# A change to a kernel

A Trainium2 kernel in raw Bass. Each change is traced through the code before it is run; then its result is given, and at the end why.

## The inputs

From the reference program:

~~~python
D_MODEL = 1024
BATCH = 1
SEQ = 128
DEPTH = 4
DEC_BATCH = 1
DEC_SEQ = 512
PAST_LEN = 128
GRID_W = 64
N_MIXERS = 3
N_FNET_LAYERS = (DEPTH + 2) // N_MIXERS
N_POOL_LAYERS = (DEPTH + 1) // N_MIXERS
N_MLA_LAYERS = DEPTH // N_MIXERS
N_FOURIER_GROUPS = 4
FOURIER_GROUP = D_MODEL // N_FOURIER_GROUPS
POOL_WINDOWS = (2, 4, 8, 16)
N_POOL_GROUPS = len(POOL_WINDOWS)
POOL_GROUP = D_MODEL // N_POOL_GROUPS
N_HEADS = 8
QK_NOPE = 128
QK_ROPE = 64
V_HEAD = 128
Q_RANK = 768
KV_RANK = 512
ROPE_AXIS = QK_ROPE // 2
ROPE_BASE = 10000.0
Q_BLOCK = 128
SM_SCALE = (QK_NOPE + QK_ROPE) ** -0.5
D_FF = 2816
CONV_W = 3
N_MOD = 6
EPS = 1e-6
kernel_name = 'hybrid_fnet_pool_mla_diffusion_step'
_drawn_inputs = setup_inputs
def setup_inputs(seed: int = 0) -> dict:
    key = jax.random.key(seed)
    ks = jax.random.split(key, 24)
    def nrm(k, shape, scale):
        return jax.random.normal(k, shape, jnp.float32) * scale
    D = D_MODEL
    return {
        'x_prompt': nrm(ks[0], (BATCH, SEQ, D), 1.0),
        'x_sample': nrm(ks[1], (DEC_BATCH, DEC_SEQ, D), 1.0),
        'cache_ckv': nrm(ks[2], (DEC_BATCH, N_MLA_LAYERS, PAST_LEN, KV_RANK), 1.0),
        'cache_kpe': nrm(ks[3], (DEC_BATCH, N_MLA_LAYERS, PAST_LEN, QK_ROPE), 1.0),
        'c': nrm(ks[4], (DEC_BATCH, D), 1.0),
        'c_ctx': nrm(ks[5], (D,), 1.0),
        'w_ada': nrm(ks[6], (DEPTH, D, N_MOD * D), D ** -0.5),
        'b_ada': nrm(ks[7], (DEPTH, N_MOD * D), 0.02),
        'w_fnet': nrm(ks[8], (N_FNET_LAYERS, D, D), D ** -0.5),
        'w_pool': nrm(ks[9], (N_POOL_LAYERS, N_POOL_GROUPS, POOL_GROUP, POOL_GROUP), POOL_GROUP ** -0.5),
        'pool_scale': 1.0 + nrm(ks[10], (N_POOL_LAYERS, D), 0.1),
        'w_dq': nrm(ks[11], (N_MLA_LAYERS, D, Q_RANK), D ** -0.5),
        'g_q': 1.0 + nrm(ks[12], (N_MLA_LAYERS, Q_RANK), 0.1),
        'w_uq': nrm(ks[13], (N_MLA_LAYERS, Q_RANK, N_HEADS * (QK_NOPE + QK_ROPE)), Q_RANK ** -0.5),
        'w_dkv': nrm(ks[14], (N_MLA_LAYERS, D, KV_RANK + QK_ROPE), D ** -0.5),
        'g_kv': 1.0 + nrm(ks[15], (N_MLA_LAYERS, KV_RANK), 0.1),
        'w_ukv': nrm(ks[16], (N_MLA_LAYERS, KV_RANK, N_HEADS * (QK_NOPE + V_HEAD)), KV_RANK ** -0.5),
        'w_o': nrm(ks[17], (N_MLA_LAYERS, N_HEADS * V_HEAD, D), (N_HEADS * V_HEAD) ** -0.5),
        'w_ffn_in': nrm(ks[18], (DEPTH, D, 2 * D_FF), D ** -0.5),
        'w_ffn_conv': nrm(ks[19], (DEPTH, CONV_W, 2 * D_FF), CONV_W ** -0.5),
        'b_ffn_conv': nrm(ks[20], (DEPTH, 2 * D_FF), 0.02),
        'w_ffn_out': nrm(ks[21], (DEPTH, D_FF, D), D_FF ** -0.5),
        'g_final': 1.0 + nrm(ks[22], (D,), 0.1),
    }
def setup_inputs(seed=0):
    import zlib
    import numpy as np
    out = dict(_drawn_inputs(seed))
    spreads = {}
    factors = {'cache_ckv': 4.129, 'cache_kpe': 7.408, 'g_q': 8.0, 'b_ffn_conv': 2.903}
    for name, (base, spread) in spreads.items():
        noise = np.random.default_rng([zlib.crc32(name.encode()), seed]).standard_normal(out[name].shape)
        drawn = base * np.exp(spread * noise) if base else spread * noise
        out[name] = __import__('jax').numpy.asarray(drawn.astype(out[name].dtype))
    for name, factor in factors.items():
        out[name] = (out[name] * factor).astype(out[name].dtype)
    return out
~~~

## The kernel

This version passes the check below. Parts that the changes do not touch are left out, as marked.

~~~python
from contextlib import ExitStack
import concourse.bass as bass
import numpy as np
from concourse import mybir
P = 128
D = 1024
KC = D // P
CTX, LAT, PAST = 128, 512, 128
GAP = 2
LAT0 = CTX + GAP
LAT1 = LAT0 + LAT
W = LAT1 + GAP
HALF = W // 2
DEPTH = 4
N_MOD = 6
MODS = N_MOD * KC
D_FF = 2816
# ... lines 18 to 23 stand in the diff
SM_SCALE = (NOPE + ROPE) ** -0.5
EPS = 1e-6
UNIT = 1024
SLOTS = 4
KEYS = LAT1 + PAST
KW = KEYS + GAP
KHALF = KW // 2
NK = LAT + PAST
SHALF = NK // 2
KTILES = NK // P
PADW = 8 + CTX + 8 + LAT + 8
PC, PL = 8, 8 + CTX + 8
MIXERS = ["fnet", "pool", "mla", "fnet"]
SH1, SC1, G1, SH2, SC2, G2 = (KC * i for i in range(N_MOD))
CHAN_AT, CTX_AT, SEQ_AT = 0, 2 * GROUP, 2 * GROUP + 130
CTX_COS, CTX_SIN = CTX // 2 + 2, CTX // 2
SEQ_COS, SEQ_SIN = LAT // 2 + 2, LAT // 2
# ... lines 41 to 44 left out
LATENT_SIZES = [UNIT] * RC + [UNIT // 2] * 2 + [UNIT] * QC
HEAD_SIZES = [RC * P, QC * P, QC * P, RC * 2 * VH, RC * P, QC * P]
T_RESULTS = [[10, 12, 14, 18, 20], [22, 24, 26, 28, 30]]
O_RESULTS = [[11, 13, 15, 19, 21], [23, 25, 27, 29, 31]]
K_RESULTS, QPE_RESULT, Q_RESULTS, ROTATION = [0, 16], 1, [2, 17], 3
V_RESULT = 4
# ... lines 51 to 57 stand in the diff
MLA_TAIL = [[2, 3, 4, 5, 6, 7], [7, 2, 3, 4, 5, 6]]
STEPS = {KC: {1: (0,), 2: (1, 2), 3: (3, 4), 4: (5,), 5: (6,), 6: (7, 8)}, 6: {1: (0, 1), 2: (2, 3, 4), 3: (5, 6), 4: (7,), 5: (8,)}}
STAGE1_ORDER = [(0, 0), (0, 1), (1, 0), (1, 1), (0, 2), (0, 3), (0, 4), (1, 2), (1, 3), (1, 4)]
EARLY_STAGE1 = 4
def layer_loads(layer):
# ... lines 63 to 74 left out
WIDE = 32
# ... lines 76 to 90 left out
FIRST_PE = [u for kind, u in FIRST_UNITS if kind == "pe"]
FIRST_DVE = [u for kind, u in FIRST_UNITS if kind == "dve"]
FIRST_MODS = G2
assert N_FIRST % SLOTS == 0 and len(FIRST_PE) + len(FIRST_DVE) == FIRST_MODS
def first_place(kind, i):
    return FIRST_UNITS.index((kind, i))
def fnet_units():
    return [("table", j) for j in range(TABLE_UNITS)] + [("nyquist", 0)] + [("fold", m) for m in range(KC)]
def fnet_place(kind):
    return [u for u, (k, i) in enumerate(fnet_units()) if k == kind]
# ... lines 101 to 120 left out
def build_backbone(nc, a):
    f32, f32r = mybir.dt.float32, mybir.dt.float32r
# ... lines 123 to 127 left out
    with ExitStack() as ctx:
# ... lines 129 to 131 left out
        def place(name, shape, dt=f32, offset=None):
            size = 4 * int(np.prod(shape[1:]))
            where = at[0] if offset is None else offset
            if offset is None:
                at[0] += size
            assert where + size <= nc.sbuf_usable_end, name
            return nc.alloc_sbuf_tensor_at(name, shape, dt, offset=where, align_bytes=4)
# ... lines 139 to 142 left out
        token_hi, token_lo = (place(f"token_{n}", [P, 5, D], f32r, h_at + 4 * KC * W * p) for p, n in enumerate(("hi", "lo")))
# ... lines 144 to 148 left out
        nyquist_raw = place("nyquist_raw", [P, UNIT], f32, rows_at)
        first_products = [place(f"first_products{z}", [P, UNIT], f32, rows_at + 12 * W + 4 * UNIT * z) for z in range(2)]
        mod = place("mod", [P, 2, MODS, 2])
        b_ada = place("b_ada", [P, 2, MODS, 2])
# ... lines 153 to 162 stand in the diff
        token_sum, token_rstd = place("token_sum", [P, 5]), place("token_rstd", [P, 5])
        zero_freq = place("zero_freq", [P, 2, KC])
        top, negtop, total, inverse = (place(n, [P, 2]) for n in ("top", "negtop", "total", "inverse"))
        g_at = at[0]
        g_hi, g_lo = place("g_hi", [P, 8, W], f32r), place("g_lo", [P, 8, W], f32r)
        freq = [place(f"freq{p}", [P, 5, D], f32r, g_at + 20 * D * p) for p in range(2)]
        cq_hi = place("cq_hi", [P, QC, W], f32r, g_at)
        cq_lo = place("cq_lo", [P, QC, W], f32r, g_at + 4 * QC * W)
        cache = place("cache", [P, RC + 1, PAST], f32, g_at)
        tail = g_at + 8 * QC * W
        ckv_raw = place("ckv_raw", [P, RC, W], f32, tail)
        q_hi, q_lo = place("q_hi", [P, W], f32r, tail), place("q_lo", [P, W], f32r, tail + 4 * W)
        pt_hi = place("pt_hi", [P, KTILES, P], f32r, tail + 8 * W)
        pt_lo = place("pt_lo", [P, KTILES, P], f32r, tail + 8 * W + 4 * NK)
        e_at = at[0]
        conv = [place(f"conv{j}", [P, W + 2], f32, e_at + 4 * (W + 2) * j) for j in range(2)]
        gated = place("gated", [P, W], f32, e_at + 8 * (W + 2))
# ... lines 180 to 186 stand in the diff
        y = place("y", [P, KC, W], f32, h_at)
        ckv_hi, ckv_lo = place("ckv_hi", [P, RC, KW], f32r), place("ckv_lo", [P, RC, KW], f32r)
        kpe_hi, kpe_lo = place("kpe_hi", [P, KW], f32r), place("kpe_lo", [P, KW], f32r)
        v_at = at[0]
# ... lines 191 to 193 left out
        cq_raw = place("cq_raw", [P, QC, W], f32, v_at)
        kpe_raw, kpe_cos, kpe_sin = (place(f"kpe_{n}", [P, W], f32, v_at + 4 * W * (QC + j))
                                     for j, n in enumerate(("raw", "cos", "sin")))
# ... lines 197 to 205 left out
        res_ffn.append([place(f"res_ffn4{p}", [P, 6 * P], f32r, e_at + 24 * P * p) for p in range(2)])
        res_ffn.append([place(f"res_ffn5{p}", [P, 6 * P], f32r, products_at + 24 * P * p) for p in range(2)])
        res_mla = [[place(f"res_mla{i}{p}", [P, UNIT], f32r, e_at + 4 * UNIT * (2 * i + p)) for p in range(2)]
# ... lines 209 to 211 left out
        assert tables_at + 16 * UNIT <= products_at and e_at + 40 * UNIT <= at[0] - 8 * D
# ... lines 213 to 228 left out
        table_loaded = sem("table_loaded")
# ... lines 230 to 262 left out
        h_full = sem("h_full")
# ... lines 264 to 267 left out
        pool_step = sem("pool_step")
        pooled_full = sem("pooled_full")
# ... lines 270 to 292 left out
        CXS, LTS = slice(0, CTX), slice(LAT0, LAT1)
        def table_pieces():
            out = []
            for at_ in range(0, TABLE_COLS, UNIT):
                end = min(at_ + UNIT, TABLE_COLS)
                out.append((tables[0][:, at_:end], tables[1][:, at_:end], end - at_))
            return out
        def strip(i, size=512):
# ... lines 301 to 307 left out
        def spectrum_pieces(c):
            bank = token_bank(c)
            return [(slice(first, last), bank[:, part, first - EVEN_COLS * part:last - EVEN_COLS * part], z)
                    for part, first, last, z in ((0, 0, SEQ_COS, 1), (0, SEQ_COS, EVEN_COLS, 0),
                                                 (1, EVEN_COLS, EVEN_COLS + SEQ_SIN, 1), (1, EVEN_COLS + SEQ_SIN, W, 0))]
        def seq_table(p, t, odd):
            at_ = SEQ_AT + t * (SEQ_COS + SEQ_SIN)
            return tables[p][:, at_ + SEQ_COS:at_ + SEQ_COS + SEQ_SIN] if odd else tables[p][:, at_:at_ + SEQ_COS]
# ... lines 316 to 362 left out
        def _(pool):
            n = Counts()
            def cut(slot, split, hi, lo, raw_size, pieces=1):
                pool.wait_ge(weights_hi, split + 1)
                step = raw_size // pieces
                for first in range(0, raw_size, step):
                    cols = slice(first, first + step)
                    done = nc.gpsimd.tensor_tensor(lo[:, cols], raw[slot][:, cols], hi[:, cols].bitcast(f32), ALU.subtract)
# ... lines 371 to 373 left out
            def pooling():
                def scale_x(c):
                    nc.gpsimd.tensor_tensor(row(XN[c % 4]), x[:, c, :], row(RSTD), ALU.mult).then_inc(xn_ready, 1)
                def pooled_lo(c):
                    pool.wait_ge(h_rounded, n.chunk + c + 1)
                    for to, cols in ((CXS, slice(PC, PC + CTX)), (LTS, slice(PL, PL + LAT))):
                        done = nc.gpsimd.tensor_tensor(h_lo[:, c, to], window[c % 2][:, cols],
                                                       h_hi[:, c, to].bitcast(f32), ALU.subtract)
# ... lines 382 to 398 left out
            def project_last(kn):
                for j, (hi, lo) in enumerate(resident(kn)):
                    if j >= 2:
                        cut((n.unit + j) % SLOTS, n.split + j, hi, lo, kn * P)
# ... lines 403 to 406 left out
            def ffn(layer):
                n.chunk += 2 * KC
                n.stat += 2
                for part, (_, count) in enumerate(PARTS):
# ... lines 411 to 429 left out
            def first_fnet():
                for j, (hi, lo, size) in enumerate(table_pieces()):
                    if j:
                        cut(first_place("table", j) % SLOTS, n.split + j, hi, lo, size)
                pool.wait_ge(weights_hi, n.split + TABLE_UNITS + 1)
                nc.gpsimd.tensor_tensor(w_nyq[1][:], nyquist_raw[:], w_nyq[0][:].bitcast(f32), ALU.subtract
# ... lines 436 to 480 left out
        def _(pe):
# ... lines 482 to 513 left out
            def late_start(kn, ready, ready_from, first, second, before_second):
# ... lines 515 to 523 left out
                first(kn - 1).then_inc(result_ready, 1)
# ... lines 525 to 619 left out
            def ffn(layer):
# ... lines 621 to 627 left out
                first = [n.unit + u for u in (0, 1, gap, gap + 1)]
                lhs = lambda j, k: [w[:, k * P:(k + 1) * P] for w in ahead[j]]
                for part, (_, count) in enumerate(PARTS):
# ... lines 631 to 638 left out
                    if part == 0:
                        first_tiles([acc[0], acc[1], sacc[1]], lhs, first[:3], skewed)
                        wait_unit(first[3])
# ... lines 642 to 747 left out
            def fnet():
# ... lines 749 to 752 left out
                for i, (pair, t) in enumerate(STAGE1_ORDER):
                    first = 0 if t == 0 else LAT0 + P * (t - 1)
# ... lines 755 to 769 left out
                for j in range(FOLDED):
# ... lines 771 to 775 left out
                    at_ = GROUP * (j % (GROUPS + 1)) if not odd else GROUP * (j - GROUPS - 1) + P
# ... lines 777 to 810 left out
            def latents():
# ... lines 812 to 822 left out
                unit_product(bank_halves(r - n.result), u + 1, 4, h_of, first=False, k0=4).then_inc(result_ready, 1)
                r, u = r + 1, u + 2
                for m in range(QC):
# ... lines 826 to 832 left out
                    if m == 1:
                        pe.wait_ge(result_taken, n.result + RC)
# ... lines 835 to 839 left out
            def attention():
                with pe.Fori(0, 2) as i:
                    for h2 in range(2):
# ... lines 843 to 859 left out
                        def values(t):
                            p = accumulator(V_RESULT + t)
                            first = [0, LAT0, LAT0 + P, LAT0 + 2 * P, LAT0 + 3 * P, LAT1][t]
# ... lines 863 to 904 left out
                        if h2 == 0:
                            pe.wait_ge(cached, 2)
                            pe.wait_ge(latent_ready, 1 + RC)
# ... lines 908 to 955 left out
        def _(act):
            n = Counts()
            def round_unit(slot, use, hi, size, free=None):
# ... lines 959 to 961 left out
                nc.scalar.activation(hi, raw[slot][:, 0:size], ACT.Copy).then_inc(weights_hi, 1)
# ... lines 963 to 990 left out
            def pool_norm(layer, target):
                for c in range(KC):
                    act.wait_ge(xn_ready, n.chunk + c + 1)
                    if c >= 2:
                        act.wait_ge(pooled_full, c - 1)
# ... lines 996 to 1003 left out
            def square(source):
                nc.scalar.activation(row(SQ), source, ACT.Square).then_inc(squared, 1)
# ... lines 1006 to 1089 left out
            def table(u, j):
                hi, _, size = table_pieces()[j]
# ... lines 1092 to 1164 left out
            def first_fnet():
# ... lines 1166 to 1178 left out
                def first_table(j):
                    u = first_place("table", j)
                    hi, _, size = table_pieces()[j]
                    round_unit(u % SLOTS, u // SLOTS + 1, hi, size)
# ... lines 1183 to 1200 left out
                for c in range(KC):
                    act.wait_ge(result_ready, c + 1)
                    act.wait_ge(mods_taken, c // 2 + 1)
                    for cols, source, z in spectrum_pieces(c):
                        done = nc.scalar.activation(g_hi[:, c, cols], source, ACT.Copy, scale=mod[:, 0, SC1 + c, z:z + 1])
# ... lines 1206 to 1208 left out
                    if c == 2:
                        for dst, name in ((ident, "ident"), (ones, "ones"), (perm, "perm"), (gains, "gains")):
# ... lines 1211 to 1216 left out
                for i, j in enumerate(C_ORDER):
# ... lines 1218 to 1271 left out
            def pool_mix(layer):
# ... lines 1273 to 1275 left out
                def round_pooled(c):
                    act.wait_ge(pooled_full, c + 1)
                    for to, cols in ((CXS, slice(PC, PC + CTX)), (LTS, slice(PL, PL + LAT))):
# ... lines 1279 to 1292 left out
            def mla(layer):
                root_half(1)
                norm_half(layer, SH1, SC1, 1)
                act.wait_ge(table_loaded, TABLES_MLA)
                nc.scalar.activation(ckv_hi[:, :, LAT1:KEYS], cache[:, 0:RC, :], ACT.Copy)
                nc.scalar.activation(kpe_hi[:, LAT1:KEYS], cache[:, RC, :], ACT.Copy).then_inc(cache_rounded, 1)
                act.wait_ge(h_ready, n.chunk)
                act.dma_start(rows[:, 5:7, :], a["rope"]).then_inc(table_loaded, 16)
# ... lines 1301 to 1309 left out
                for m in range(RC):
# ... lines 1311 to 1322 left out
                for m in range(RC):
# ... lines 1324 to 1328 left out
                for m in range(2, QC):
# ... lines 1330 to 1333 left out
                for m in range(QC):
                    act.wait_ge(latent_normed, RC + m + 1)
                    nc.scalar.activation(cq_hi[:, m, :], cq_raw[:, m, :], ACT.Copy).then_inc(latent_rounded, 1)
                act.wait_ge(stored, 32)
                act.wait_ge(latent_ready, 1 + RC + QC)
# ... lines 1339 to 1352 left out
            def attend(i, h2):
                r = n.result + 64 * i + 32 * h2
                s = n.score + 20 * i + 10 * h2
                def ring(j, free):
                    at_ = 6 * h2 + j
                    round_ring(at_ % SLOTS, n.unit // SLOTS + 3 * i + at_ // SLOTS + 1, free,
# ... lines 1359 to 1422 left out
            nc.scalar.preload_act_table(ACT.Silu)
            act.wait_ge(setup_done, 1)
            act.wait_ge(first_loaded, FIRST_LOADS)
            nc.scalar.activation(cond_columns[:], cond_columns[:], ACT.Silu).then_inc(cond_ready, 1)
            load_layer(0)
# ... lines 1428 to 1435 stand in the diff
                    modulated(layer)
                    {"fnet": fnet, "pool": pool_mix, "mla": mla}[kind](layer)
                else:
                    first_fnet()
# ... lines 1440 to 1450 left out
        def _(dve):
# ... lines 1452 to 1461 left out
            def lo_part(ready, hi, lo, full, inc, rounded=h_rounded):
                dve.wait_ge(rounded, ready)
                nc.vector.tensor_tensor(lo, full, hi.bitcast(f32), ALU.subtract).then_inc(inc, 1)
# ... lines 1465 to 1470 left out
            def scale_half(layer, scale, b, c):
                for z, cols in PIECES[b]:
                    done = nc.vector.scalar_tensor_tensor(row(XN[c % 4])[:, cols], x[:, c, cols],
                                                          mod[:, layer % 2, scale + c, z:z + 1], row(RSTD)[:, cols],
                                                          ALU.mult, ALU.mult)
                done.then_inc(xn_ready, 1)
            def norm_step(layer, shift, scale, b, c):
# ... lines 1478 to 1481 left out
                if c:
                    dve.wait_ge(xn_ready, n.chunk + c)
                    dve.wait_ge(h_rounded, n.chunk + c)
                    for z, cols in PIECES[b]:
                        done = nc.vector.scalar_tensor_tensor(h_lo[:, c - 1, cols], row(XN[(c - 1) % 4])[:, cols],
                                                              mod[:, layer % 2, shift + c - 1, z:z + 1],
                                                              h_hi[:, c - 1, cols].bitcast(f32), ALU.add, ALU.subtract)
# ... lines 1489 to 1493 left out
            def clear_gaps():
                for h in (h_hi, h_lo):
                    for first in (CTX, LAT1):
                        nc.vector.memset(h[:, :, first:first + GAP].bitcast(f32), 0.0)
# ... lines 1498 to 1502 left out
            def take(r, rounded, pieces):
                dve.wait_ge(result_rounded, rounded)
                for lo, hi, src in pieces:
                    done = nc.vector.tensor_tensor(lo, src, hi.bitcast(f32), ALU.subtract)
# ... lines 1507 to 1511 left out
            def project_last(kn, gate, norm=None, final=False):
# ... lines 1513 to 1518 left out
                def update_half(m, i, b):
                    dve.wait_ge(result_ready, N + head + i + 1)
                    for z, cols in PIECES[b]:
                        first = cols.start - SPANS[b].start
                        done = nc.vector.scalar_tensor_tensor(
                            x[:, m, cols], half_bank(i)[:, first:first + cols.stop - cols.start], gate(m)(z),
                            x[:, m, cols], ALU.mult, ALU.add)
# ... lines 1526 to 1531 left out
                for i, m in enumerate(tail[0]):
                    update_half(m, i, 0)
                    add_half(i, 0)
                for i, m in enumerate(tail[1]):
# ... lines 1536 to 1549 left out
            def output(c, b):
                nc.vector.scalar_tensor_tensor(y[:, c, SPANS[b]], x[:, c, SPANS[b]], g_final[:, c:c + 1],
                                               row(RSTD)[:, SPANS[b]], ALU.mult, ALU.mult).then_inc(y_ready, 1)
            def project_with_units(gate, layer, more):
                first = n.ada
                for j, units in enumerate(EXTRA_TURNS[more]):
                    if more == 4:
                        update_x(j, j, gate(j), j % 2, False)
                    for _ in range(units):
                        u = n.unit + EXTRA_PLACES[more][n.ada - first]
# ... lines 1560 to 1563 left out
                n.unit += n.ada - first
            def update_folded(layer, m, base):
# ... lines 1566 to 1568 left out
                spans = ((0, 0, CTX, SEQ_COS, SEQ_SIN), (1, LAT0, LAT, 0, 0))
                def add(to, src, gate):
                    return nc.vector.scalar_tensor_tensor(to, src, gate, to, ALU.mult, ALU.add)
# ... lines 1572 to 1583 left out
            def update_x(c, j, gate, pair, squares):
                dve.wait_ge(result_ready, n.result + j + 1)
                for cond_, x0, x1, bank, p0 in ((0, 0, CTX, 0, 0), (1, LAT0, HALF, 0, LAT0), (1, HALF, LAT1, 1, 0)):
                    xs = x[:, ds(c, 1), x0:x1].rearrange("p o t -> p (o t)")
                    done = nc.vector.scalar_tensor_tensor(xs, acc[pair][:, bank, p0:p0 + x1 - x0], gate(cond_), xs,
                                                          ALU.mult, ALU.add)
# ... lines 1590 to 1598 left out
            def modulate(layer, index, slot, use, count, buffer=None):
# ... lines 1600 to 1602 left out
                for z, signal in enumerate((ada_summed, unit_done[slot])):
                    nc.vector.scalar_tensor_tensor(
                        out[z][:], raw[slot][:], 1.0, cond[:, z, :], ALU.mult, ALU.mult,
                        accum_out=mod[:, layer % 2, ds(index, 1), z:z + 1].rearrange("p o t -> p (o t)")
                    ).then_inc(signal, 1)
            def add_bias(layer, first, last):
                of_layer = mod[:, layer % 2, first:last, :]
                biased[0] += 1
                nc.vector.tensor_tensor(of_layer, of_layer, b_ada[:, layer % 2, first:last, :], ALU.add
                                        ).then_inc(ada_biased, 1)
                dve.wait_ge(ada_biased, biased[0])
                if not any(first <= scale < last for scale in (SC1, SC2)):
                    return
                for scale in (SC1, SC2):
                    if first <= scale < last:
# ... lines 1618 to 1620 left out
            def ffn(layer):
# ... lines 1622 to 1633 left out
                for part, (_, count) in enumerate(PARTS):
# ... lines 1635 to 1641 left out
                    def pair(i, z, banks, in_first=False):
# ... lines 1643 to 1645 left out
                        for half in range(2):
# ... lines 1647 to 1651 left out
                            nc.vector.scalar_tensor_tensor(to, halves(banks[half]), tap(0), to, ALU.mult, ALU.add
# ... lines 1653 to 1655 left out
                            nc.vector.scalar_tensor_tensor(to, halves(banks[half]), tap(2), to, ALU.mult, ALU.add
# ... lines 1657 to 1661 left out
                        nc.vector.tensor_tensor(gated[:], gated[:], conv[1][:, 1:W + 1], ALU.mult
# ... lines 1663 to 1665 left out
                        nc.vector.tensor_tensor(
                            g_lo[:, gc, :].rearrange("p o t -> p (o t)"), gated[:],
                            g_hi[:, gc, :].rearrange("p o t -> p (o t)").bitcast(f32), ALU.subtract
# ... lines 1669 to 1695 left out
            def fold_unit(u, m):
# ... lines 1697 to 1700 left out
                nc.vector.tensor_tensor(sums[m][:, 4 * P:], down, up, ALU.subtract).then_inc(unit_done[slot], 1)
            def fold_lo(m, folds):
                dve.wait_ge(folded_hi, folds + m + 1)
                nc.vector.tensor_tensor(w_lo[m % 2][:], sums[m][:], w_hi[m % 2][:].bitcast(f32), ALU.subtract
                                        ).then_inc(folded_lo, 1)
            def negate_gate(layer, first=0, last=KC):
                nc.vector.tensor_scalar(minus_gate[:, first:last, :], mod[:, layer % 2, G1 + first:G1 + last, :], -1.0,
                                        None, ALU.mult).then_inc(gate_negated, 1)
# ... lines 1709 to 1726 left out
            def first_fnet():
# ... lines 1728 to 1730 left out
                def unit(index):
# ... lines 1732 to 1737 left out
                    for z, signal in enumerate((ada_summed, unit_done[u % SLOTS])):
                        nc.vector.scalar_tensor_tensor(
                            first_products[z][:], raw[u % SLOTS][:], 1.0, cond[:, z, :], ALU.mult, ALU.mult,
# ... lines 1741 to 1745 left out
                def take_modulations(first, count, bank, column, plus_one):
                    u = first_place("pe", first + count - 1)
                    dve.wait_ge(unit_done[u % SLOTS], u // SLOTS + 1)
                    flat = lambda t: t[:, 0, first:first + count, :]
                    source = sacc[1][:, bank, WIDE * column:WIDE * (column + count)].rearrange(
                        "p (u n) -> p u n", n=WIDE)[:, :, 0:2]
                    if plus_one:
                        return nc.vector.scalar_tensor_tensor(flat(mod), source, 1.0, flat(b_ada), ALU.add, ALU.add)
                    return nc.vector.tensor_tensor(flat(mod), source, flat(b_ada), ALU.add)
                def take_tokens(c):
# ... lines 1756 to 1758 left out
                    for cols, source, z in spectrum_pieces(c):
                        done = nc.vector.scalar_tensor_tensor(g_lo[:, c, cols], source, mod[:, 0, SC1 + c, z:z + 1],
                                                              g_hi[:, c, cols].bitcast(f32), ALU.mult, ALU.subtract)
                    done.then_inc(result_taken, 1)
                def token_lo_of(t):
                    u = first_place("token", t)
                    dve.wait_ge(token_rounded, T_ORDER.index(t) + 1)
                    nc.vector.scalar_tensor_tensor(token_lo[:, t, :], raw[u % SLOTS][:], token_rstd[:, t:t + 1],
                                                   token_hi[:, t, :].bitcast(f32), ALU.mult, ALU.subtract
# ... lines 1768 to 1770 left out
                hi, lo, size = table_pieces()[0]
                slot = first_place("table", 0) % SLOTS
                dve.wait_ge(weights_hi, 1)
                nc.vector.tensor_tensor(lo, raw[slot][:, 0:size], hi.bitcast(f32), ALU.subtract
                                        ).then_inc(unit_done[slot], 1)
                for i, t in enumerate(T_ORDER):
# ... lines 1777 to 1798 left out
                for z in range(2):
                    done = nc.vector.tensor_tensor(zero_freq[:, z, :], zero_freq[:, z, :], mod[:, 0, SC1:SC1 + KC, 1 - z],
                                                   ALU.mult)
                done.then_inc(zero_step, 1)
                dve.wait_ge(zero_step, 1)
                for z, size in enumerate((LAT, CTX)):
                    done = nc.vector.scalar_tensor_tensor(zero_freq[:, z, :], mod[:, 0, SH1:SH1 + KC, 1 - z],
                                                          float(np.sqrt(size)), zero_freq[:, z, :], ALU.mult, ALU.add)
# ... lines 1807 to 1809 left out
                nc.vector.tensor_tensor(g_lo[:, :, 0:SEQ_COS + 1:SEQ_COS], zero_freq[:].rearrange("p z c -> p c z"),
                                        g_hi[:, :, 0:SEQ_COS + 1:SEQ_COS].bitcast(f32), ALU.subtract
                                        ).then_inc(zero_ready, 1)
                n.result = KC
                for i, j in enumerate(C_ORDER):
# ... lines 1815 to 1826 left out
                def late(m):
# ... lines 1828 to 1832 left out
                    if m == KC - 1:
                        last = first_place("pe", SH2 + KC - 1)
                        dve.wait_ge(unit_done[last % SLOTS], last // SLOTS + 1)
# ... lines 1836 to 1873 left out
            def pool_mix(layer):
                steps = [0]
                def step(ins):
                    steps[0] += 1
                    ins.then_inc(pool_step, 1)
                    dve.wait_ge(pool_step, steps[0])
                for t in padded:
                    for lo, hi in ((0, PC), (PC + CTX, PL), (PL + LAT, PADW)):
                        last = nc.vector.memset(t[:, lo:hi], 0.0)
                step(last)
                for z in range(2):
# ... lines 1885 to 1896 stand in the diff
                    levels = c // 2 + 1
                    a_, b_ = window[c % 2], scratch
                    outs = [a_ if (levels - l) % 2 == 0 else b_ for l in range(levels)]
                    for level in range(levels):
                        back = 1 if level == 0 else 2 ** (level - 1)
                        ahead = 0 if level == 0 else back
                        lo, hi = lo + back, hi - ahead
                        out = outs[level]
                        step(nc.vector.tensor_tensor(out[:, lo:hi], source[:, lo - back:hi - back],
# ... lines 1906 to 1915 stand in the diff
                after_project(n, 4)
            def mla(layer):
                norm_half(layer, SH1, SC1, 1)
                for t in (ckv_hi, ckv_lo):
                    nc.vector.memset(t[:, :, KEYS:KW].bitcast(f32), 0.0)
                nc.vector.memset(kpe_lo[:, KEYS:KW].bitcast(f32), 0.0).then_inc(cached, 1)
                dve.wait_ge(cache_rounded, 1)
                nc.vector.tensor_tensor(kpe_lo[:, LAT1:KEYS], cache[:, RC, :], kpe_hi[:, LAT1:KEYS].bitcast(f32),
                                        ALU.subtract)
                nc.vector.tensor_tensor(ckv_lo[:, :, LAT1:KEYS], cache[:, 0:RC, :],
                                        ckv_hi[:, :, LAT1:KEYS].bitcast(f32), ALU.subtract).then_inc(cached, 1)
                r0 = n.result
                dve.wait_ge(sum_cleared, n.cleared)
                for m in range(RC):
# ... lines 1930 to 1935 left out
                dve.wait_ge(table_loaded, TABLES_ROPE)
                nc.vector.tensor_tensor(kpe_cos[:], kpe_raw[:], tab_cos, ALU.mult).then_inc(rope_step, 1)
                nc.vector.memset(sum_q, 0.0).then_inc(rope_step, 1)
                dve.wait_ge(rope_step, 2)
                add_square(sum_q, RC, result_taken, latent_squared)
                dve.wait_ge(result_ready, r0 + 7)
                nc.vector.tensor_tensor(two(kpe_sin[:]), halves(latent_bank(6)), two(tab_sin), ALU.mult
# ... lines 1943 to 1947 left out
                add_square(sum_q, RC + 1, result_taken, latent_squared)
                recip(row(RSTD))
                def normed(raw_, gain, rstd, width=W):
                    nc.vector.scalar_tensor_tensor(raw_, raw_, gain, rstd, ALU.mult, ALU.mult
                                                   ).then_inc(latent_normed, 1)
                for m in range(RC):
                    normed(ckv_raw[:, m, :], g_kv[:, m:m + 1], row(RSTD))
                dve.wait_ge(latent_normed, RC)
                for m in range(RC):
                    lo_part(2 + m, ckv_hi[:, m, 0:LAT1], ckv_lo[:, m, 0:LAT1], ckv_raw[:, m, 0:LAT1],
                            latent_ready, latent_rounded)
                for m in range(2, QC):
                    dve.wait_ge(result_taken, r0 + 6 + m)
                    add_square(sum_q, RC + m, result_taken, latent_squared)
                recip(rstd_q)
                for m in range(QC):
                    normed(cq_raw[:, m, :], g_q[:, m:m + 1], rstd_q)
                dve.wait_ge(latent_normed, RC + QC)
                for m in range(QC):
                    lo_part(RC + 2 + m, cq_hi[:, m, :], cq_lo[:, m, :], cq_raw[:, m, :], latent_ready, latent_rounded)
# ... lines 1968 to 1980 left out
            def attend(i, h2):
# ... lines 1982 to 1991 left out
                def maximum(hh, t):
# ... lines 1993 to 1999 left out
                    nc.vector.tensor_scalar(negtop[:, b:b + 1], top[:, b:b + 1], -SM_SCALE, None, ALU.mult
                                            ).then_inc(bias_done, 1)
                def normalise(hh, t):
# ... lines 2003 to 2009 left out
                    nc.vector.tensor_scalar(pr, pr, inverse[:, b:b + 1], None, ALU.mult).then_inc(score_taken, 1)
                def take_transposed(hh, t):
# ... lines 2012 to 2014 left out
                    take(None, rounded + index, [(lo, hi, src) for (lo, src), (hi, _) in zip(
# ... lines 2016 to 2027 left out
                nc.vector.tensor_tensor(two(q_rot), halves(acc[1]), two(tab_sin), ALU.mult).then_inc(result_taken, 1)
                nc.vector.tensor_tensor(q_raw, q_raw, tab_cos, ALU.mult).then_inc(rope_step, 1)
# ... lines 2030 to 2033 left out
                nc.vector.tensor_tensor(qpe_lo[:], q_rot, qpe_hi[:].bitcast(f32), ALU.subtract).then_inc(rope_step, 1)
# ... lines 2035 to 2064 left out
            for layer, kind in enumerate(MIXERS):
                if layer:
                    {"fnet": fnet, "pool": pool_mix, "mla": mla}[kind](layer)
# ... lines 2068 to 2073 left out
def _weight_units(w, rows=None, cols=None):
    k, m = w.shape
    u = w.reshape(k // P, P, m // P, P).transpose(2, 1, 0, 3).reshape(m // P, P, k)
    return _padded(u)
def _padded(u):
    out = np.zeros((u.shape[0], P, UNIT), np.float32)
    out[:, :, :u.shape[2]] = u
    return out
def _fourier_units():
    def angle(size):
        i = np.arange(size)
        return 2 * np.pi * ((i[:, None] * i[None, :]) % size) / size
    def halves(size, cos_cols):
        a = angle(size)
        cos = np.zeros((size, cos_cols))
# ... lines 2089 to 2093 left out
    seq = np.concatenate(halves(LAT, SEQ_COS), 1).reshape(4, P, SEQ_COS + SEQ_SIN)
    flat = np.concatenate([*chan.reshape(2, P, GROUP), *halves(CTX, CTX_COS), *seq], 1).astype(np.float32)
    return [flat[:, at:at + UNIT] for at in range(0, TABLE_COLS, UNIT)]
def _fold_units(w):
    rows = w.reshape(GROUPS, GROUP, KC, P)
    up, down = np.arange(P), (GROUP - np.arange(P)) % GROUP
    blocks = lambda r: r.transpose(2, 1, 0, 3)
    fold = np.concatenate([blocks(rows[:, up]), blocks(rows[:, down])], 2).reshape(KC, P, D)
    nyquist = np.zeros((P, KC, P), np.float32)
    nyquist[:GROUPS] = rows[:, P]
    return fold, nyquist.reshape(P, D)
def _fnet_stream(w):
    fold, nyquist = _fold_units(w)
    arrays = {"table": _fourier_units(), "fold": fold, "nyquist": [nyquist]}
    return np.stack([_padded(arrays[kind][i][None])[0] for kind, i in fnet_units()])
def _first_stream(w, ada):
    tokens = np.concatenate([w["x_prompt"][0], w["x_sample"][0]]).reshape(5, P, D)
    arrays = {"token": tokens, "table": _fourier_units(), "fold": _fold_units(w["w_fnet"][0])[0],
              "pe": _weight_units(w["w_ada"][0]), "dve": ada}
    return np.stack([_padded(arrays[kind][i][None])[0] for kind, i in FIRST_UNITS])
def _stream(w):
    ada = [w["w_ada"][l].T.reshape(MODS, P, D) for l in range(DEPTH)]
    out = []
    for layer, kind in enumerate(MIXERS):
        if layer == 0:
            out.append(_first_stream(w, ada[0]))
        elif kind == "fnet":
            out.append(_fnet_stream(w["w_fnet"][1]))
        elif kind == "pool":
            g = w["w_pool"][0].reshape(GROUPS, 2, P, 2, P).transpose(0, 2, 3, 1, 4).reshape(GROUPS, P, 4 * P)
            u = _padded(g)
            out += [u]
        else:
# ... lines 2127 to 2131 left out
            uq = w["w_uq"][0].reshape(Q_RANK, HEADS, NOPE + ROPE)
            ukv = w["w_ukv"][0].reshape(KV_RANK, HEADS, NOPE + VH)
            for h in range(0, HEADS, 2):
                v = ukv[:, h:h + 2, NOPE:].reshape(RC, P, 2 * VH).transpose(1, 0, 2).reshape(1, P, RC * 2 * VH)
                kq = [[_weight_units(ukv[:, k, :NOPE]), _weight_units(uq[:, k, :NOPE])] for k in (h, h + 1)]
                rotated = _weight_units(uq[:, h:h + 2, NOPE:].reshape(Q_RANK, 2 * ROPE))
# ... lines 2138 to 2143 left out
        for part, (first, count) in enumerate(PARTS):
            for p in range(first, first + count):
# ... lines 2146 to 2149 left out
            u, more = _weight_units(w_out[first * P:(first + count) * P]), extra(layer, part)
# ... lines 2151 to 2153 left out
            units = np.empty((KC + more, P, UNIT), np.float32)
# ... lines 2155 to 2159 left out
def _tokens(ctx_t, lat_t):
    c = ctx_t.shape[0]
    out = np.zeros((c // P, P, W), np.float32)
    out[:, :, 0:CTX] = ctx_t.reshape(c // P, P, CTX)
    out[:, :, LAT0:LAT1] = lat_t.reshape(c // P, P, LAT)
    return out
def _rope_tables():
    grid_w, axis = 64, ROPE // 2
    inv = (1.0 / (np.float32(10000.0) ** (np.arange(0, axis, 2, dtype=np.float32) / np.float32(axis)))).astype(np.float32)
    t = np.arange(LAT)
    out = np.zeros((P, 2, W), np.float32)
    out[:, 0, 0:CTX] = 1.0
    swap = np.zeros((P, P), np.float32)
    for p in range(P):
        d = p % ROPE
        pos = (t // grid_w if d < axis else t % grid_w).astype(np.float32)
        ang = pos * inv[d % (axis // 2)]
        upper = d % axis >= axis // 2
        out[p, 0, LAT0:LAT1] = np.cos(ang)
# ... lines 2179 to 2193 stand in the diff
    import concourse.bacc as bacc
    from concourse.bass_utils import run_bass_kernel_spmd
    w = {k: np.asarray(v) for k, v in inputs.items()}
    rope, swap = _rope_tables()
    conv = np.concatenate([w["w_ffn_conv"], w["b_ffn_conv"][:, None]], 1)
    cache = np.zeros((P, RC + 1, PAST), np.float32)
    cache[:, :RC] = w["cache_ckv"][0, 0].T.reshape(RC, P, PAST).transpose(1, 0, 2)
    cache[:, RC] = np.concatenate([w["cache_kpe"][0, 0].T] * 2, 0)
    arrays = {
        "stream": _stream(w),
        "x": _tokens(w["x_prompt"][0].T, w["x_sample"][0].T),
        "cond": np.broadcast_to(np.stack([w["c_ctx"], w["c"][0]]), (P, 2, D)),
        "cond_columns": np.stack([_columns(w["c_ctx"]), _columns(w["c"][0])] * (WIDE // 2), -1),
# ... lines 2207 to 2220 stand in the diff
    nc = bacc.Bacc("TRN2", target_bir_lowering=False, num_devices=1)
    f32 = mybir.dt.float32
    aps = {k: nc.dram_tensor(f"in_{k}", v.shape, f32, kind="ExternalInput").ap() for k, v in arrays.items()}
    aps |= {k: nc.dram_tensor(f"out_{k}", s, f32, kind="ExternalOutput").ap() for k, s in outs.items()}
    build_backbone(nc, aps)
    r = run_bass_kernel_spmd(nc, [{f"in_{k}": v for k, v in arrays.items()}], core_ids=[0]).results[0]
    y = r["out_y"].reshape(D, W)
    ckv = r["out_state_ckv"].transpose(1, 0, 2).reshape(KV_RANK, CTX)
    return (np.ascontiguousarray(y[:, :CTX].T)[None], np.ascontiguousarray(y[:, LAT0:LAT1].T)[None],
            np.ascontiguousarray(ckv.T)[None, None], np.ascontiguousarray(r["out_state_kpe"].T)[None, None])
~~~

## The check

Each version is built for the chip and then run in the instruction-level simulator with its race detector on. The run must end, and the outputs must be finite and agree with the reference within bounds. A version can fail by a data race, a semaphore race, a deadlock, NaN or inf, wrong values, a read of memory that it has not written, or a refusal by the build. The simulator fills memory that was never written with NaN and refuses most reads of bytes that still belong to an earlier tile. The race detector takes semaphore waits and drains, with what follows from them, as order. Queue order serves between TensorE's matmuls and transposes, except in the row-tile case below; on another engine it does not order a compute instruction's write after an earlier compute instruction's read, whatever the distance. It also counts as data races, when nothing orders them, two engines on one PSUM bank and 32-partition quadrant, reads included; two matmuls from different row tiles of one tiling mode into one bank and quadrant; and two Pool instructions in which different Q7 cores both read or both write the same 16 partitions, the cores being counted from each operand's start partition. A wait on an engine's compute instruction covers its earlier compute instructions. Most reads of SBUF or PSUM bytes last written under another tensor's name are refused, padding included.

## Change 1, to the kernel above

~~~diff
--- before.py
+++ after.py
@@ -18,6 +18,7 @@
 PAIRS = D_FF // P
 PARTS = [(0, 8), (8, 8), (16, 6)]
 GROUPS, GROUP = 4, 256
+POOL_WINDOWS = (2, 4, 8, 16)
 HEADS, NOPE, ROPE, VH = 8, 128, 64, 128
 Q_RANK, KV_RANK = 768, 512
 QC, RC = Q_RANK // P, KV_RANK // P
@@ -51,7 +52,8 @@
 Q_TILES = [(LAT0 + P * t, LAT0, SHALF, 2) for t in range(4)] + [(0, 0, CTX, 1)]
 FIRST_LOADS = 16 * 2
 SMALL_LOADS = 16 * 5
-TABLES_POOL, TABLES_MLA, TABLES_ROPE = 16, 32, 48
+TABLES_MLA, TABLES_ROPE = 16, 32
+EDGE = 8
 SPANS = [slice(0, HALF), slice(HALF, W)]
 PIECES = [[(0, slice(0, CTX)), (1, slice(LAT0, HALF))], [(1, slice(HALF, LAT1))]]
 FFN_TAIL = [list(range(KC)), list(range(KC))]
@@ -153,10 +155,11 @@
         conv_w = place("conv_w", [P, 2 * PAIRS, 4])
         ident, ones, perm = place("ident", [P, P]), place("ones", [P, P]), place("perm", [P, P])
         cond_columns = place("cond_columns", [P, KC, WIDE], f32, rows_at + 12 * W + 8 * UNIT)
-        gains = place("gains", [P, QC + RC + 2 * KC])
+        gains = place("gains", [P, QC + RC + 2 * KC + 2 * EDGE * len(POOL_WINDOWS)])
         g_q, g_kv = gains[:, 0:QC], gains[:, QC:QC + RC]
         g_final = gains[:, QC + RC:QC + RC + KC]
-        pool_scale = gains[:, QC + RC + KC:]
+        pool_scale = gains[:, QC + RC + KC:QC + RC + 2 * KC]
+        edges = gains[:, QC + RC + 2 * KC:]
         eps = place("eps", [P, 1])
         gate_pool = place("gate_pool", [P, KC, 2])
         minus_gate = place("minus_gate", [P, KC, 2])
@@ -180,7 +183,6 @@
         tables_at = e_at + 8 * (W + 2) + 4 * W
         tables = [place(f"tables{p}", [P, TABLE_COLS], f32r, tables_at + 4 * TABLE_COLS * p) for p in range(2)]
         nyquist = [place(f"nyquist{p}", [P, 5, P], f32r, e_at + 20 * P * p) for p in range(2)]
-        inv_count = place("inv_count", [P, 4, PADW], f32, e_at)
         padded = [place(f"padded{j}", [P, PADW], f32, e_at + 4 * PADW * (4 + j)) for j in range(2)]
         window = [place(f"window{j}", [P, PADW], f32, e_at + 4 * PADW * (6 + j)) for j in range(2)]
         scratch = place("scratch", [P, PADW], f32, e_at + 4 * PADW * 8)
@@ -1428,8 +1430,6 @@
             for layer, kind in enumerate(MIXERS):
                 if layer:
                     load_layer(layer)
-                    if kind == "pool":
-                        act.dma_start(inv_count[:], a["inv_count"]).then_inc(table_loaded, 16)
                     if kind == "mla":
                         act.wait_ge(result_ready, n.result)
                         act.dma_start(cache[:], a["cache"]).then_inc(table_loaded, 16)
@@ -1885,12 +1885,13 @@
                     last = nc.vector.tensor_tensor(gate_pool[:, :, z], mod[:, layer % 2, G1:G1 + KC, z],
                                                    pool_scale, ALU.mult)
                 step(last)
-                dve.wait_ge(table_loaded, TABLES_POOL)
                 recip_half(1)
                 clear_sum()
                 for c in range(KC):
                     n.full += 1
                     dve.wait_ge(h_full, n.full)
+                    if c:
+                        dve.wait_ge(pooled_full, c)
                     if c >= 2:
                         dve.wait_ge(h_ready, n.chunk + c - 1)
                     source, lo, hi = padded[c % 2], 0, PADW
@@ -1906,10 +1907,15 @@
                                                      source[:, lo + ahead:hi + ahead], ALU.add))
                         source = out
                     out = window[c % 2]
-                    step(nc.vector.tensor_tensor(out[:, PC:PL + LAT], source[:, PC:PL + LAT],
-                                                 inv_count[:, c // 2, PC:PL + LAT], ALU.mult))
-                    nc.vector.tensor_tensor(out[:, PC:PL + LAT], out[:, PC:PL + LAT], padded[c % 2][:, PC:PL + LAT],
-                                            ALU.subtract).then_inc(pooled_full, 1)
+                    for start, size in ((PC, CTX), (PL, LAT)):
+                        for side, first in enumerate((start, start + size - EDGE)):
+                            of_edge = source[:, first:first + EDGE]
+                            at_ = 2 * EDGE * (c // 2) + EDGE * side
+                            last = nc.vector.tensor_tensor(of_edge, of_edge, edges[:, at_:at_ + EDGE], ALU.mult)
+                    step(last)
+                    nc.vector.scalar_tensor_tensor(out[:, PC:PL + LAT], source[:, PC:PL + LAT], 1.0 / POOL_WINDOWS[c // 2],
+                                                   padded[c % 2][:, PC:PL + LAT], ALU.mult, ALU.subtract
+                                                   ).then_inc(pooled_full, 1)
                 n.chunk += KC
                 for c in range(KC):
                     update_x(c, c, lambda z: gate_pool[:, c, z:z + 1], c % 2, True)
@@ -2179,15 +2185,13 @@
         out[p, 1, LAT0:LAT1] = np.sin(ang) if upper else -np.sin(ang)
         swap[p - axis // 2 if upper else p + axis // 2, p] = 1.0
     return out, swap
-def _inverse_counts():
-    out = np.zeros((4, PADW), np.float32)
-    for g in range(4):
-        w = 2 ** (g + 1)
-        for start, size in ((PC, CTX), (PL, LAT)):
-            t = np.arange(size)
-            lo, hi = np.clip(t - w // 2, 0, size), np.clip(t - w // 2 + w, 0, size)
-            out[g, start:start + size] = 1.0 / (hi - lo)
-    return np.ascontiguousarray(np.broadcast_to(out, (P, 4, PADW)))
+def _edges():
+    out = np.zeros((len(POOL_WINDOWS), 2, EDGE), np.float32)
+    t = np.arange(2 * EDGE)
+    for g, w in enumerate(POOL_WINDOWS):
+        lo, hi = np.clip(t - w // 2, 0, 2 * EDGE), np.clip(t - w // 2 + w, 0, 2 * EDGE)
+        out[g] = (w / (hi - lo)).reshape(2, EDGE)
+    return np.broadcast_to(out.reshape(1, -1), (P, out.size))
 def _columns(v):
     return np.moveaxis(v.reshape(*v.shape[:-1], -1, P), -1, -2)
 def kernel(**inputs):
@@ -2207,14 +2211,13 @@
         "b_ada": np.stack([_columns(w["b_ada"])] * 2, -1),
         "conv_w": _columns(conv).transpose(0, 2, 3, 1),
         "gains": np.concatenate([_columns(w["g_q"][0]), _columns(w["g_kv"][0]), _columns(w["g_final"]),
-                                 _columns(w["pool_scale"][0])], 1),
+                                 _columns(w["pool_scale"][0]), _edges()], 1),
         "cache": cache,
         "rope": rope,
         "nyquist": _fold_units(w["w_fnet"][0])[1],
         "perm": swap,
         "ident": np.eye(P, dtype=np.float32),
         "ones": np.ones((P, P), np.float32),
-        "inv_count": _inverse_counts(),
     }
     arrays = {k: np.ascontiguousarray(v) for k, v in arrays.items()}
     outs = {"y": (KC, P, W), "state_ckv": (P, RC, CTX), "state_kpe": (ROPE, CTX)}
~~~

### Trace

1. The diff in order.
   - `POOL_WINDOWS = (2, 4, 8, 16)` is a new Python constant.
   - `TABLES_POOL` goes; `TABLES_MLA, TABLES_ROPE` drop from 32, 48 to 16, 32; `EDGE = 8` is new.
   - `gains` grows by 2·8·4 = 64 floats; `pool_scale` gets an end; `edges` is its tail.
   - `inv_count` (at `e_at`, 4·PADW floats) is removed.
   - ACT's load of `inv_count` with its `table_loaded` +16 is removed.
   - DVE's `dve.wait_ge(table_loaded, TABLES_POOL)` is removed; `if c: dve.wait_ge(pooled_full, c)` is added.
   - The inverse-count multiply and subtract become four edge multiplies, a `step`, and one `scalar_tensor_tensor`.
   - Host: `_inverse_counts` becomes `_edges`; `gains` gets the edges; the `inv_count` array goes.

2. Space. `gains` grows 256 bytes per partition through `place`, which advances `at[0]`. `inv_count` had an explicit offset, so its removal frees nothing. Everything placed later, `y` at `h_at` apart, shifts by 256 bytes. The total cannot be formed from the printed lines; the growth is small. Apart from `y`, the offsets of later buffers are relative to `g_at`, `e_at`, `at[0]`, so overlays move together. `cond_columns` and `rows_at` come from the earlier region. 256 keeps alignment.

3. Shape of `gains`. Columns: QC 6 + RC 4 + 2·8 = 26, plus 64 = 90. Host: 6 + 4 + 8 + 8 + 64 = 90, each piece [128, n]; `_columns` of a vector of 1024 gives [128, 8]. `_edges` returns [128, 64]. Concatenation on axis 1 matches. `pool_scale` = columns 18 to 26, still [P, 8], as the gate product needs. `edges` = 26 to 90.

4. Does the load of `gains` reach `edges` before the first read? It is issued by ACT in `first_fnet` at `c == 2`, for `(gains, "gains")`; the copy is of the whole tensor as far as the name shows. The semaphore line is left out. `pool_mix` already reads `pool_scale` from the same tensor on DVE before the loop, in the gate product that ends in `step(last)`; the same DMA delivers the edge columns, so whatever wait covers one covers the other. The pool layer is layer 1, after layer 0's loads of `ident` and the rest. Closed by one DMA carrying both.

5. Values of `_edges`. t runs 0..15 with size 16. For w = 16: lo = clip(t−8), hi = clip(t+8, ..16). t = 0: 0 to 8, count 8, factor 2. t = 7: 0 to 15, count 15, factor 16/15. t = 8: 0 to 16, count 16, factor 1. t = 15: 7 to 16, count 9, factor 16/9. In the true size 512, t = 511: lo 503, hi 512, count 9. Equal. t = 504 maps to 8: lo 496, hi 512, 16. Equal. For w = 2: t = 0: lo 0, hi 1, count 1, factor 2; t = 15: 14 to 16, factor 1. The interior factor is 1, since back w/2 ≤ 8 and ahead w/2 − 1 ≤ 7. Reshape (2, 8) puts first edge in side 0, last edge in side 1. Index `2*EDGE*(c//2) + EDGE*side` matches the flattened (4, 2, 8). Group c // 2: each group is 256 channels, two chunks. Right.

6. Does scaling the edges then 1/w reproduce 1/count? sum · (w/count) · (1/w). Yes, to rounding. `float` 1/w is an exact power of two.

7. In-place edge multiply: which tensor is `source`? After the levels, `source = outs[-1]`; levels − 1 = l gives (levels − l) = 1, odd, so `b_` = `scratch`. For c = 0: levels 1, outs = [scratch]. c = 2: levels 2: l = 0 even → window, l = 1 → scratch. c = 6: levels 4: window, scratch, window, scratch. So `source` is always `scratch`, never `padded`, and the in-place write does not spoil the subtrahend. The regions: PC = 8..16, 128..136, PL = 144..152, 648..656; disjoint. The last level's range: lo accumulates 1+1+2+4 = 8 for c = 6, hi shrinks by 7 from 664 to 657; PL + LAT = 656, inside. All written.

8. DVE ordering. Each level sum is a `step`, whose wait covers the instruction. The four edge multiplies run without waits between them on disjoint bytes; `step(last)` attaches the increment to the last one, and a wait on a compute instruction covers earlier compute instructions of that engine. Then `scalar_tensor_tensor` reads `source` after that. Closed.

9. Write after read on `scratch`. The final `scalar_tensor_tensor` of chunk c reads `scratch` and has only `pooled_full` on it. For c = 1 the first level writes `scratch` (levels 1), on the same engine, and queue order does not order a write after an earlier read. Previously the last step read `scratch` and then waited. The new line `if c: dve.wait_ge(pooled_full, c)` waits for the count c, that is the c-th final instruction, chunk c − 1. c = 1 waits 1, c = 7 waits 7. Does `pooled_full` have another incrementer? ACT waits `pooled_full, c - 1` and `c + 1`, absolute counts, with a single pool layer in `MIXERS`; consistent with DVE as sole incrementer. The race is closed.

10. Write of `window[c % 2]`. Its readers on other engines are ACT's rounding and Pool's `pooled_lo`. DVE's first write to it in chunk c is covered by `h_ready ≥ n.chunk + c − 1`, i.e. `pooled_lo` of c − 2, which itself awaited `h_rounded`. For chunk c ≥ 2 the wait precedes the levels and the final write. The previous in-place use of `window` as intermediate at c ≥ 2 is stepped. Unchanged.

11. Could the new wait deadlock? It waits only on an instruction already issued by DVE itself, which has no pending input. ACT's refill of `padded[c % 2]` for c waits `pooled_full, c - 1` — the final read of chunk c − 2; the read remains in the incrementing instruction. No cycle.

12. `table_loaded`. Producers left: ACT's cache DMA and ACT's rope DMA, 16 each. MLA waits 16, then 32. The rope DMA is issued after `act.wait_ge(table_loaded, TABLES_MLA)`, so no mixing. The removed wait also gated DVE behind the inv_count load only; the memory at `e_at` is now not written there. What did that load order? `padded` at `e_at + 16·PADW` onward is written by DVE memsets before the removed wait, so those never relied on it.

13. Is the tail at `e_at` read under an old name? `inv_count` bytes were later rewritten by `conv`, by `gated` and by the buffers at `tables_at` before reading. Removing a writer leaves `conv`'s own writes; columns untouched by it were earlier cleared or written under left-out lines. For layer 1, `conv` had been used in layer 0's FFN under its own name; its edge columns 0 and W + 1 may be set per layer in left-out lines, and fewer overwrites cannot harm.

14. Operand legality. `scalar_tensor_tensor(out, in0, 1.0/w, in1, mult, subtract)` uses an immediate and two SBUF inputs at partition 0. `out` aliases neither input. Gap columns 136..144 of `source` lie within written range for every level, hence finite. ACT and Pool read only `CXS` and `LTS` data anyway.

15. Weighing. The riskiest access is the next chunk's write of `scratch` after the final read, closed by `dve.wait_ge(pooled_full, c)`. After the loop, `update_x` does not touch `scratch`; the FFN's later reuse of the bytes comes after `result_ready` chains that rest on `pooled_full`. Forecast: passes.

Verdict before the run: it passes the check (chance of passing: 88 in 100).

### Result

The version passed the check. It also gave the right result on a Trainium2 chip.

## Why change 1 passed

A near version failed with a data race:

~~~text
RaceCondition: Single-core race (core 0)
WRITE(scratch_109) without proper synchronization with prior op READ(scratch_109) which is DVE instruction #628, but this WRITE is only synchronized with DVE instructions through #627.
Prior Instruction I-15406 : DVE TensorScalarPtr wait:S[pool_step]>=4 out=[dt.float32@window0_107_set+8:[[664, 128], [1, 648]]] in=[dt.float32@scratch_109_set+8:[[664, 128], [1, 648]], 0.5, dt.float32@padded0_105_set+8:[[664, 128], [1, 648]]] op0=AluOpType.mult reverse0=False op1=AluOpType.subtract reverse1=False apply_transpose=False is_tensor_scalar_addr=False is_scalar_tensor_tensor=True is_tensor_tensor_scan=False negate_second_output=False  update:S[pooled_full]++1
[cut]
~~~

From that version to this one:

~~~diff
--- before.py
+++ after.py
@@ -1891,4 +1891,6 @@
                     n.full += 1
                     dve.wait_ge(h_full, n.full)
+                    if c:
+                        dve.wait_ge(pooled_full, c)
                     if c >= 2:
                         dve.wait_ge(h_ready, n.chunk + c - 1)
~~~

The riskiest consequence of the change is that the chunk's last instruction became a reader of `scratch`. In the code before, the multiply by `inv_count` read `source` inside a `step`, so a wait followed that read. Now the closing `scalar_tensor_tensor` reads `source`, which is always `scratch`, and increments only `pooled_full`.

For c = 1 there is one level and `outs` is `[scratch]`, so its first addition writes `scratch`. The check states the rule: outside TensorE, queue order does not order a write after an earlier read. `if c: dve.wait_ge(pooled_full, c)` makes chunk c wait for the closing instruction of chunk c − 1.

The near version lacks only those two lines. Its message names I-15406, with `window0`, `padded0` and factor 0.5, so c = 0. It waits for `pool_step` 4: pads, gate, one level, edges. That is DVE #628, and the later write is ordered only through #627, likely the last edge multiply. The part of the message printed here names no writing instruction; by the code it is likely c = 1's first addition. Chunks 4 and 5 also write `scratch` at their first level (not run).

The wait cannot hang, since it names an instruction DVE has already issued.

The trace in hindsight. Step 9 decided it: it found the unordered write to `scratch` and closed it with the added `pooled_full` wait, the very line the near version lacks. Step 7's finding that `source` is always `scratch` agrees with the message's operand. Steps 2, 4, 13 and 15 rested partly on left-out lines: the space total, the wait for the `gains` load, the `conv` edge columns, and the FFN's reuse of the bytes. The pass settles those for the simulator, and the chip run gave the right result.

To carry over. When a fusion moves the last read of a shared scratch buffer into an instruction outside the old wait, look for the next write to that buffer on the same VectorE queue and for a wait on that reader or on a later compute instruction of its engine, or an explicit drain, before it.
